# A change to a kernel

A Trainium2 kernel in Tile for eight cores. Each change is traced through the code before it is run; then its result is given, and at the end why.

## The inputs

From the reference program:

~~~python
D_MODEL = 1024
BATCH = 1
SEQ = 512
DEPTH = 1
RET_HEADS = 4
RET_DK = 128
RET_DV = D_MODEL // RET_HEADS
GDN_HEADS = 4
GDN_DK = 128
GDN_DV = D_MODEL // GDN_HEADS
CHUNK = 64
CONV_K = 4
N_GROUPS = 4
EXPERTS_PER_GROUP = 4
TOP_K = 2
D_FF_EXPERT = 512
ROPE_BASE = 10000.0
NORM_EPS = 1e-6
L2_EPS = 1e-6
N_MOD = 6
RET_QK = RET_HEADS * RET_DK
RET_V = RET_HEADS * RET_DV
GDN_QK = GDN_HEADS * GDN_DK
GDN_V = GDN_HEADS * GDN_DV
IN_WIDTHS = (RET_QK, RET_QK, RET_V, RET_V, GDN_QK, GDN_QK, GDN_V, GDN_V, GDN_HEADS, GDN_HEADS, D_MODEL, D_MODEL)
D_IN = sum(IN_WIDTHS)
F32 = jnp.float32
kernel_name = 'hybrid_retention_gdn_hmoe_block'
_drawn_inputs = setup_float32
def setup_float32(seed: int = 0) -> dict:
    key = jax.random.key(0)
    ks = jax.random.split(key, 20)
    L, G, E, F = DEPTH, N_GROUPS, EXPERTS_PER_GROUP, D_FF_EXPERT
    def nrm(k, shape, scale):
        return jax.random.normal(k, shape, F32) * scale
    dt = jnp.exp(jax.random.uniform(ks[8], (L, GDN_HEADS), F32, math.log(1e-3), math.log(1e-1)))
    return {
        'x': nrm(ks[0], (BATCH, SEQ, D_MODEL), 1.0),
        'c': nrm(ks[1], (BATCH, D_MODEL), 1.0),
        'mod_w': nrm(ks[2], (L, D_MODEL, N_MOD * D_MODEL), 0.5 * D_MODEL ** -0.5),
        'mod_b': nrm(ks[3], (L, N_MOD * D_MODEL), 0.02),
        'norm_mix_w': 1.0 + nrm(ks[4], (L, D_MODEL), 0.02),
        'w_in': nrm(ks[5], (L, D_MODEL, D_IN), D_MODEL ** -0.5),
        'gdn_conv_w': nrm(ks[6], (L, CONV_K, 2 * GDN_QK + GDN_V), CONV_K ** -0.5),
        'gdn_a_log': jnp.log(jax.random.uniform(ks[7], (L, GDN_HEADS), F32, 1.0, 16.0)),
        'gdn_dt_bias': dt + jnp.log(-jnp.expm1(-dt)),
        'gdn_norm_w': 1.0 + nrm(ks[9], (L, GDN_DV), 0.02),
        'w_out': nrm(ks[10], (L, D_MODEL, D_MODEL), D_MODEL ** -0.5),
        'norm_ffn_w': 1.0 + nrm(ks[11], (L, D_MODEL), 0.02),
        'w_group': nrm(ks[12], (L, D_MODEL, G), D_MODEL ** -0.5),
        'b_group': nrm(ks[13], (L, G), 0.01),
        'w_router': nrm(ks[14], (L, D_MODEL, G * E), D_MODEL ** -0.5),
        'b_router': nrm(ks[15], (L, G, E), 0.01),
        'w_gate': nrm(ks[16], (L, G, E, D_MODEL, F), D_MODEL ** -0.5),
        'w_up': nrm(ks[17], (L, G, E, D_MODEL, F), D_MODEL ** -0.5),
        'w_down': nrm(ks[18], (L, G, E, F, D_MODEL), F ** -0.5),
        'norm_out_w': 1.0 + nrm(ks[19], (D_MODEL,), 0.02),
    }
def setup_float32(seed=0):
    import zlib
    import numpy as np
    out = dict(_drawn_inputs(seed))
    spreads = {}
    factors = {'mod_b': 2.874,
     'norm_mix_w': 6.74,
     'gdn_norm_w': 8.0,
     'norm_ffn_w': 5.133,
     'b_group': 8.0,
     'b_router': 56.727,
     'norm_out_w': 7.823}
    for name, (base, spread) in spreads.items():
        noise = np.random.default_rng([zlib.crc32(name.encode()), seed]).standard_normal(out[name].shape)
        drawn = base * np.exp(spread * noise) if base else spread * noise
        out[name] = jnp.asarray(drawn.astype(out[name].dtype))
    for name, factor in factors.items():
        out[name] = (out[name] * factor).astype(out[name].dtype)
    return out
def setup_inputs():
    return {k: jnp.asarray(v).astype(jnp.bfloat16) for k, v in setup_float32(0).items()}
~~~

## The kernel

This version passes the check below. Parts that the changes do not touch are left out, as marked.

~~~python
import ml_dtypes
import numpy as np
import concourse.tile as tile
from concourse import mybir, bass
from concourse.kernels.custom_comms.mesh import (
    tile_mesh_allgather_device,
    tile_mesh_alltoall_device,
)
BF = mybir.dt.bfloat16
F32 = mybir.dt.float32
F16 = mybir.dt.float16
AF = mybir.ActivationFunctionType
ALU = mybir.AluOpType
AX = mybir.AxisListType
G8 = [list(range(8))]
T, D, DT = 512, 1024, 8
EPS = 1e-6
RS = 2.0 ** -6
NEG = -1e30
LN10 = float(np.log(1024.0))
OFF = dict(rq=0, rk=512, rv=1024, rg=2048, gq=3072, gk=3584, gv=4096, gz=5120, ga=6144, gb=6148, gta=6152, gtb=7176)
def input_shard_spec():
    c = ("core_a", "core_b", "hbm")
    return {
        "c": (None, c),
        "mod_w": (None, c, None),
        "w_gate": (None, None, None, None, None),
    }
def _tables():
    k = np.arange(128)
    perm = np.zeros((128, 128))
    perm[(k + 64) % 128, k] = 1.0
    i, j = k[None, :], k[:, None]
    bd = ((i // 16) == (j // 16)).astype(np.float64)
    half = 64
    invf = (1.0 / (np.float32(10000.0) ** (np.arange(half, dtype=np.float32) / np.float32(half)))).astype(np.float32)
    ang = (np.arange(T, dtype=np.float32)[:, None] * invf[None, :]).astype(np.float32).astype(np.float64)
    cos = np.tile(np.cos(ang).T, (2, 1))
    sin = np.concatenate([-np.sin(ang).T, np.sin(ang).T], 0)
    x = np.arange(T)[None, :]
    dm = []
    for h in range(4):
# ... lines 43 to 45 left out
    t["f16"] = np.concatenate([np.eye(128), perm, bd, 1.0 - bd, np.tile(1.0 + k[None, :], (128, 1))], 1).astype(np.float16)
    t["rope"] = np.concatenate([cos, sin], 1).astype(np.float16)
    t["bf"] = np.concatenate([np.eye(128), np.where(i > j, 0.0, NEG), np.where(i >= j, 0.0, NEG)], 1).astype(ml_dtypes.bfloat16)
    tp = np.concatenate([3 * np.arange(16) + b for b in range(3)] + [48 + np.arange(16)])
    pm = np.zeros((128, 64))
    pm[tp, np.arange(64)] = 1.0
    t["bf"] = np.concatenate([t["bf"], pm.astype(ml_dtypes.bfloat16)], 1)
    t["f32"] = np.concatenate([np.eye(128), (j <= i), ((i // 2) == (j // 2))], 1).astype(np.float32)
    t["dm"] = np.concatenate(dm, 0).astype(np.float16)
    t["oh"] = np.eye(4).astype(np.float32)
    return t
def kernel(tc, ins, outs):
    nc = tc.nc
    SP = nc.sync
    tabs = {n: nc.inline_tensor(a, name="tab_" + n) for n, a in _tables().items()}
    cm = tc.tile_pool(name="const", bufs=1)
    cp = cm.__enter__()
    ent = [cm]
    def pool(name, bufs=1, space=None):
        kw = {} if space is None else dict(space=space)
        m = tc.tile_pool(name=name, bufs=bufs, **kw)
        p = m.__enter__()
        ent.append(m)
        return p
    p1m = tc.tile_pool(name="ph1", bufs=1)
    p1 = p1m.__enter__()
    p0m = tc.tile_pool(name="ph0", bufs=1)
    p0 = p0m.__enter__()
    pw_ = [p1]
    cur = [cp]
    def tl(shape, dt, name):
        return cur[0].tile(shape, dt, name=name)
    PP = pool("psp", 2, bass.MemoryType.PSUM)
    PG = pool("psg", 4, bass.MemoryType.PSUM)
    PS = pool("pss", 2, bass.MemoryType.PSUM)
    def mm(out, lhsT, rhs, start=True, stop=True):
        return nc.tensor.matmul(out, lhsT, rhs, start=start, stop=stop)
    def pp():
        return PP.tile([128, 512], F32, name="pp")
    def pg():
        return PG.tile([128, 512], F32, name="pg")
    def psm():
        return PS.tile([128, 512], F32, name="pss")
    ET = mybir.EngineType
    def warm(n, w=512):
        p = psm()
        for i in range(n):
            mm(p[:, 0:w], wz[:, 0:128], wz[:].unsqueeze(1).to_broadcast([128, w // 128, 128]))
    order = tc.manual_schedule(engines={ET.Activation, ET.SP, ET.PE, ET.DVE})
    order.__enter__()
    nc.scalar.preload_act_table_set("natural_log_exp_and_others")
    wz = tl([128, 128], BF, "wz")
    nc.vector.memset(wz[:], 0.0)
    xs = p0.tile([128, 4, D], BF, name="xs")
    for i in range(4):
        nc.scalar.dma_start(out=xs[:, i, :], in_=ins["x"][0, i * 128:(i + 1) * 128, :])
    ccol = tl([128, 1], BF, "ccol")
    SP.dma_start(out=ccol[:], in_=ins["c"][:, :].rearrange("o p -> p o"))
    c16 = tl([128, 640], F16, "c16")
    nc.gpsimd.dma_start(out=c16[:, 0:128], in_=tabs["f16"][:, 0:128])
    id16, perm, bd1, nbd1, iota = (c16[:, q * 128:(q + 1) * 128] for q in range(5))
    mw = p1.tile([128, 6144], BF, name="mw")
    SP.dma_start(out=mw[:, 0:2048], in_=ins["mod_w"][0, :, 0:2048])
    pid = SP.partition_id()
    hid = SP.snap(pid // 2)
    jid = SP.snap(pid % 2)
    cbf = tl([128, 448], BF, "cbf")
    SP.dma_start(out=cbf[:], in_=tabs["bf"][:, :])
    idbf, mst, mca = (cbf[:, q * 128:(q + 1) * 128] for q in range(3))
    SP.dma_start(out=c16[:, 128:640], in_=tabs["f16"][:, 128:640])
    vrow = tl([73, 128], BF, "vrow")
    SP.dma_start(out=vrow[0:48, :], in_=ins["mod_b"][0].rearrange("(r p) -> r p", p=128))
    SP.dma_start(out=vrow[48:56, :], in_=ins["norm_mix_w"][0].rearrange("(r p) -> r p", p=128))
    SP.dma_start(out=vrow[56:64, :], in_=ins["norm_ffn_w"][0].rearrange("(r p) -> r p", p=128))
    SP.dma_start(out=vrow[64:72, :], in_=ins["norm_out_w"][:].rearrange("(r p) -> r p", p=128))
    SP.dma_start(out=vrow[72:73, :], in_=ins["gdn_norm_w"][0:1, bass.ds(SP.snap(jid * 128), 128)])
    W = {}
    def wload(n, perv):
        t = pw_[0].tile([128, DT, 128], BF, name="w_" + n)
        off = (pid * 128 + OFF[n]) if perv else (hid * 128 + OFF[n])
        SP.dma_start(out=t[:], in_=ins["w_in"][0, :, bass.ds(SP.snap(off), 128)].rearrange("(a p) c -> p a c", p=128))
        W[n] = t
    wload("gk", False)
    wab = tl([128, DT, 8], BF, "wab")
    SP.dma_start(out=wab[:], in_=ins["w_in"][0, :, 6144:6152].rearrange("(a p) c -> p a c", p=128))
    dtb = tl([128, 8], BF, "dtb")
    nc.gpsimd.memset(dtb[:], 0.0)
    nc.gpsimd.dma_start(out=dtb[:, 0:4], in_=ins["gdn_dt_bias"][0:1, :].to_broadcast([128, 4]))
    alg = tl([128, 4], BF, "alg")
    nc.gpsimd.dma_start(out=alg[:], in_=ins["gdn_a_log"][0:1, :].to_broadcast([128, 4]))
    ohh = tl([128, 4], F32, "ohh")
    SP.dma_start(out=ohh[:], in_=tabs["oh"][bass.ds(hid, 1), :].to_broadcast([128, 4]))
    cw = ins["gdn_conv_w"]
    crow = tl([12, 128], BF, "crow")
    for i, off in ((0, hid * 128), (1, hid * 128 + 512), (2, pid * 128 + 1024)):
        SP.dma_start(out=crow[4 * i:4 * i + 4, :], in_=cw[0, :, bass.ds(SP.snap(off), 128)])
    wload("gq", False)
    wload("gv", True)
    c32 = tl([128, 384], F32, "c32")
    SP.dma_start(out=c32[:], in_=tabs["f32"][:, :])
    id32, triu, pairm = (c32[:, q * 128:(q + 1) * 128] for q in range(3))
    wload("gz", True)
    wload("gtb", True)
    u01 = tl([128, 128], BF, "u01")
    nc.vector.tensor_scalar(u01[:], mst, 0.0, None, op0=ALU.is_ge)
    epst = tl([128, 1], F32, "epst")
    nc.vector.memset(epst[:], EPS)
    onesb = tl([128, 128], BF, "onesb")
    nc.gpsimd.memset(onesb[:], 1.0)
    ones32 = tl([128, 128], F32, "ones32")
    nc.gpsimd.memset(ones32[:], 1.0)
    sg8 = tl([128, 8], F32, "sg8")
    nc.gpsimd.memset(sg8[:, 0:4], 1.0)
    nc.gpsimd.memset(sg8[:, 4:8], -1.0)
    e0 = tl([128, 1], F32, "e0")
    nc.vector.tensor_scalar(e0[:], ccol[:], -80.0, None, op0=ALU.max)
    nc.scalar.activation(e0[:], e0[:], AF.Exp, scale=-1.0)
    nc.vector.tensor_scalar(e0[:], e0[:], 1.0, None, op0=ALU.add)
    nc.vector.reciprocal(e0[:], e0[:])
    sc = tl([128, 1], F16, "sc")
    nc.vector.tensor_mul(sc[:], e0[:], ccol[:])
    def modsend(lo, n, nm):
        pm = psm()
        for q in range(n):
            mm(pm[:, q:q + 1], mw[:, (lo + q) * 128:(lo + q + 1) * 128], sc[:])
        part = cp.tile([128, n], F32, name="mp" + nm)
        nc.scalar.activation(part[:], pm[:, 0:n], AF.Copy)
        allp = cp.tile([128, 8, n], F32, name="ma" + nm)
        tile_mesh_allgather_device(tc, allp[:], part[:], "R p f -> S p R f", replica_groups=G8)
        return allp
    def modrecv(allp, lo, n, nm):
        m = cp.tile([128, n], F32, name="mod" + nm)
        nc.vector.tensor_reduce(out=m[:], in_=allp[:].rearrange("p r f -> p f r"), axis=AX.X, op=ALU.add)
        nc.vector.tensor_add(m[:], m[:], vcol[:, lo:lo + n])
        return m
    cur[0] = p1
    ss = tl([128, 4], F32, "ss")
    sqj = p0.tile([128, D], BF, name="sqj")
    sqk = p0.tile([128, D], BF, name="sqk")
    xh = p0.tile([128, 4, D], F16, name="xh")
    rstd = tl([128, 4], F32, "rstd")
    ssx = tl([128, 2], F32, "ssx")
    def ssq3():
        nc.scalar.activation(sqj[:, 0:512], xs[:, 3, 0:512], AF.Square, accum_out=ssx[:, 0:1])
        nc.vector.scalar_tensor_tensor(sqk[:, 0:512], xs[:, 3, 512:1024], 1.0, xs[:, 3, 512:1024], op0=ALU.mult, op1=ALU.mult, accum_out=ssx[:, 1:2])
        nc.vector.tensor_add(ss[:, 3:4], ssx[:, 0:1], ssx[:, 1:2])
    def ssq(i):
        if i % 2 == 0:
            nc.scalar.activation(sqj[:], xs[:, i, :], AF.Square, accum_out=ss[:, i:i + 1])
        else:
            nc.vector.scalar_tensor_tensor(sqk[:], xs[:, i, :], 1.0, xs[:, i, :], op0=ALU.mult, op1=ALU.mult, accum_out=ss[:, i:i + 1])
    def xnorm(i):
        nc.scalar.activation(rstd[:, i:i + 2], ss[:, i:i + 2], AF.Ln, scale=1.0 / D, bias=epst[:])
        nc.scalar.activation(rstd[:, i:i + 2], rstd[:, i:i + 2], AF.Exp, scale=-0.5)
        for u in (i, i + 1):
            nc.vector.tensor_scalar(xh[:, u, :], xs[:, u, :], rstd[:, u:u + 1], None, op0=ALU.mult)
    warm(10)
    ssq(0)
    mra = modsend(0, 16, "a")
# ... lines 205 to 207 left out
    ssq3()
    warm(18)
    nc.scalar.activation(rstd[:, 2:4], ss[:, 2:4], AF.Ln, scale=1.0 / D, bias=epst[:])
    nc.scalar.activation(rstd[:, 2:4], rstd[:, 2:4], AF.Exp, scale=-0.5)
    m1 = cp.tile([128, 16], F32, name="moda")
    nc.vector.tensor_reduce(out=m1[:], in_=mra[:].rearrange("p r f -> p f r"), axis=AX.X, op=ALU.add)
    for u in (2, 3):
        nc.vector.tensor_scalar(xh[:, u, :], xs[:, u, :], rstd[:, u:u + 1], None, op0=ALU.mult)
    pv = psm()
    pvb = pv[:].bitcast(BF)
    nc.tensor.transpose(pvb[:, 0:73], vrow[0:73, :], idbf[0:73, 0:73])
    vcol = cp.tile([128, 73], F32, name="vcol")
    nc.scalar.activation(vcol[:], pvb[:, 0:73], AF.Copy)
    gnw = vcol[:, 72:73]
    vNO = cp.tile([128, 4, 48, 2], BF, name="vNO")
    nc.gpsimd.tensor_copy(vNO[:], vcol[:, 64:72].rearrange("p (h q) -> p q h", q=4).unsqueeze(2).to_broadcast([128, 4, 48, 2]))
    nc.vector.tensor_add(m1[:], m1[:], vcol[:, 0:16])
    amod = tl([128, 8], F32, "amod")
    nc.vector.scalar_tensor_tensor(amod[:], m1[:, 8:16], 1.0, vcol[:, 48:56], op0=ALU.add, op1=ALU.mult)
    xmT = tl([128, DT, T], F16, "xmT")
    for d2 in range(4):
# ... lines 229 to 233 left out
        for q in range(2):
            d = 2 * d2 + q
            if d % 2 == 0 or d == 7:
                nc.vector.tensor_scalar(xmT[:, d, :], pxv[:, q * 512:(q + 1) * 512], amod[:, d:d + 1], m1[:, d:d + 1], op0=ALU.mult, op1=ALU.add)
            else:
                nc.scalar.activation(xmT[:, d, :], pxv[:, q * 512:(q + 1) * 512], AF.Identity, scale=amod[:, d:d + 1], bias=m1[:, d:d + 1])
    p0m.__exit__(None, None, None)
    p3m = tc.tile_pool(name="ph3", bufs=1)
    pw_[0] = p3m.__enter__()
    cur[0] = cp
    wload("rk", False)
    wload("rq", False)
    rope = cp.tile([128, 2, 512], F16, name="rope")
    SP.dma_start(out=rope[:], in_=tabs["rope"][:, :].rearrange("p (a t) -> p a t", a=2))
    cos, sin = rope[:, 0, :], rope[:, 1, :]
    wload("rg", True)
    wload("gta", True)
    wload("rv", True)
    dmh = tl([128, T], F16, "dmh")
    SP.dma_start(out=dmh[:], in_=tabs["dm"][bass.ds(SP.snap(hid * 128), 128), :])
# ... lines 254 to 281 left out
    def mkdiag(a):
        for i in range(4):
            nc.vector.tensor_scalar(diag[:, a, i, :], id16[:], ccv[:, a * 4 + i:a * 4 + i + 1], None, op0=ALU.mult)
    def projh(n, p, hf):
        for k in range(4 * hf, 4 * hf + 4):
            mm(p[:], W[n][:, k, :], xmT[:, k, :], start=(k == 0), stop=(k == DT - 1))
    def projT(n):
        p = pp()
        projh(n, p, 0)
        projh(n, p, 1)
        return p
    raws = {}
    for n in ("gk", "gq", "gv"):
        r = tl([128, T + 4], F16, "raw" + n)
        nc.gpsimd.memset(r[:, 0:4], 0.0)
        raws[n] = r
    def conv(a, n):
        cpz = pp()
        for i in range(4):
            mm(cpz[:], diag[:, a, i, :], raws[n][:, 1 + i:1 + i + T], start=(i == 0), stop=(i == 3))
        return cpz
    p = projT("gk")
    nc.scalar.activation(raws["gk"][:, 4:], p[:], AF.Copy)
# ... lines 305 to 312 left out
    xabs = tl([128, 4, 8], F32, "xabs")
    nc.vector.scalar_tensor_tensor(xabs[:], xab[:], -1.0, xab[:], op0=ALU.mult, op1=ALU.max)
    lnl = tl([128, 4, 8], F32, "lnl")
    ea = tl([128, 4], F32, "ea")
# ... lines 317 to 321 left out
    nc.vector.tensor_mul(ea[:], ea[:], ohh[:])
    nc.vector.tensor_scalar(ea[:], ea[:], -1.0, None, op0=ALU.mult)
    nohh = tl([128, 4], F32, "nohh")
    nc.vector.tensor_scalar(nohh[:], ohh[:], -1.0, None, op0=ALU.mult)
    sp = tl([128, 4, 8], F32, "sp")
    spa = tl([128, 4, 8], F32, "spa")
    ld = tl([128, 4], F32, "ld")
    lb = tl([128, 4], F32, "lb")
    nc.vector.scalar_tensor_tensor(sp[:], xab[:], 0.0, lnl[:], op0=ALU.max, op1=ALU.add)
    nc.vector.tensor_tensor(spa[:, :, 0:4], sp[:, :, 0:4], ea[:].unsqueeze(1).to_broadcast([128, 4, 4]), op=ALU.mult)
    nc.vector.tensor_reduce(out=ld[:], in_=spa[:, :, 0:4], axis=AX.X, op=ALU.add)
    nc.vector.tensor_tensor(spa[:, :, 4:8], sp[:, :, 4:8], nohh[:].unsqueeze(1).to_broadcast([128, 4, 4]), op=ALU.mult)
    nc.vector.tensor_reduce(out=lb[:], in_=spa[:, :, 4:8], axis=AX.X, op=ALU.add)
    nc.vector.tensor_copy(raws["gq"][:, 4:], p[:])
    pgc = psm()
# ... lines 337 to 346 left out
    cK = tl([128, 4], F32, "cK")
    nc.vector.tensor_scalar(cK[:], g[:, 0:4], -1.0, None, op0=ALU.mult)
    nc.vector.tensor_sub(cols[:, 1, :], g[:, 4:8], g[:, 0:4])
    nc.vector.tensor_copy(cols[:, 2, :], lb[:])
# ... lines 351 to 358 left out
    pks = pg()
    mm(pks[:], onesb[:], ksq[:])
    nc.vector.tensor_mul(qsq[:], qT[:], qT[:])
    pRA = pg()
    for n in range(4):
        s = slice(n * 128, (n + 1) * 128)
        mm(pRA[:, s], cols[:, 0, n:n + 1].to_broadcast([128, 128]), id32[:], True, False)
        mm(pRA[:, s], idbf[:], mst[:], False, True)
    pqs = pg()
    mm(pqs[:], onesb[:], qsq[:])
    knr = tl([128, T], F16, "knr")
    knl = tl([128, T], F32, "knl")
# ... lines 371 to 383 left out
    U = tl([128, T], F16, "U")
# ... lines 385 to 389 left out
    for n in range(4):
        s = slice(n * 128, (n + 1) * 128)
        mm(pRQ2[:, s], g[:, n:n + 1].to_broadcast([128, 128]), id32[:], True, False)
        mm(pRQ2[:, s], idbf[:], mca[:], False, True)
    pt = pg()
    ptv = pt[:].bitcast(F16)
    for n in range(4):
        s = slice(n * 128, (n + 1) * 128)
        nc.tensor.transpose(ptv[:, s], U[:, s], id16[:])
    r4 = lambda t: t.rearrange("p (n t) -> p n t", n=4)
    b4 = lambda t: t.unsqueeze(1).to_broadcast([128, 4, 128])
    Ub = tl([128, T], F16, "Ub")
    nc.vector.tensor_tensor(r4(Ub[:]), r4(U[:]), b4(bd1), op=ALU.mult)
# ... lines 403 to 411 left out
    def bc4(col):
        return col.unsqueeze(2).to_broadcast([128, 4, 128])
    id4 = b4(id16)
    def prod(l, r):
        p = pg()
        for n in range(4):
            s = slice(n * 128, (n + 1) * 128)
            mm(p[:, s], l[:, s], r[:, s])
        return p
    def ev(p, name, eng):
        t = tl([128, T], F16, name)
        if eng == "a":
            nc.scalar.activation(t[:], p[:], AF.Copy)
        else:
            nc.vector.tensor_copy(t[:], p[:])
        return t
    def evadd(p, o, name):
        t = tl([128, T], F16, name)
        nc.vector.tensor_tensor(t[:], p[:], o[:], op=ALU.add)
        return t
    IU = tl([128, T], F16, "IU")
    nc.gpsimd.tensor_tensor(r4(IU[:]), r4(Ub[:]), id4, op=ALU.add)
    eI = tl([128, 4, 128], F16, "eI")
    nc.gpsimd.tensor_tensor(eI[:], id4, bc4(ecol[:, 3, :]), op=ALU.mult)
    ro = {}
    fs = {}
    def f_rope(n, hf):
        if hf == 0:
            fs[n] = pp()
        projh(n, fs[n], hf)
        if hf == 1:
            r = tl([128, T], F16, "rr")
            nc.scalar.activation(r[:], fs[n][:], AF.Copy, scale=1.0 if n == "rk" else 128.0 ** -0.5 * RS)
            fs[n + "r"] = r
    def f_rope2(n):
        r = fs[n + "r"]
        p2 = pp()
        mm(p2[:], perm[:], r[:])
        t1 = tl([128, T], F16, "t1")
        nc.vector.tensor_mul(t1[:], r[:], cos[:])
        t2 = tl([128, T], F16, "t2")
        nc.vector.tensor_tensor(t2[:], p2[:], sin[:], op=ALU.mult)
        o = tl([128, T], F16, "ro" + n)
        nc.vector.tensor_add(o[:], t1[:], t2[:])
        ro[n] = o
    rv = tl([128, 4, 128], F16, "rv")
    def f_rv(hf):
        if hf == 0:
            fs["rv"] = pp()
        pv2 = fs["rv"]
        for i in (2 * hf, 2 * hf + 1):
            for k in range(DT):
                mm(pv2[:, i * 128:(i + 1) * 128], xmT[:, k, i * 128:(i + 1) * 128], W["rv"][:, k, :], start=(k == 0), stop=(k == DT - 1))
        if hf == 1:
            nc.scalar.activation(rv[:], pv2[:].rearrange("p (n t) -> p n t", n=4), AF.Copy)
    sd = []
    def f_score(J):
        w = T - 128 * J
        ps = pp()
        mm(ps[:, 0:w], ro["rk"][:, J * 128:(J + 1) * 128], ro["rq"][:, J * 128:])
        t = tl([128, w], F16, f"sd{J}")
        nc.vector.tensor_tensor(t[:], ps[:, 0:w], dmh[:, 0:w], op=ALU.mult)
        sd.append(t)
    def f_por():
        por = psm()
        for J in range(4):
            mm(por[:, J * 128:], rv[:, J, :], sd[J][:], start=(J == 0), stop=(J == 3))
        fs["por"] = por
    def f_gate(n, nm, hf):
        if hf == 0:
            fs[n] = pp()
        projh(n, fs[n], hf)
        if hf == 1:
            z = tl([128, T], F16, "z0" if n in ("gz", "rg") else "z1")
            if n in ("gz", "rg"):
                nc.scalar.activation(z[:], fs[n][:], AF.Silu)
                fs["z" + nm] = z
            else:
                nc.scalar.activation(z[:], fs[n][:], AF.Tanh, scale=0.5)
                gg = tl([128, T], F16, "gg" + nm)
# ... lines 492 to 494 left out
    def stats(p, nm):
        pay = tl([128, 8, 96], F32, "pay" + nm)
        pays[nm] = pay
        sq = ksq if nm == "B" else qsq
        nc.scalar.activation(sq[:], p[:], AF.Square)
        pq = pg()
        mm(pq[:], onesb[:], sq[:])
        return pq
    def stats2(pq, nm):
        nc.scalar.activation(pays[nm][:, :, 32:96], pq[:].rearrange("p (s t) -> p s t", s=8), AF.Copy)
    def send(p, gg, scal, nm):
        nc.vector.scalar_tensor_tensor(pays[nm][:].bitcast(F16)[:, :, 0:64], p[:].rearrange("p (s t) -> p s t", s=8), scal, gg[:].rearrange("p (s t) -> p s t", s=8), op0=ALU.mult, op1=ALU.mult)
        rec = cp.tile([128, 8, 96], F32, name="rec" + nm)
        tile_mesh_alltoall_device(tc, rec[:], pays[nm][:], replica_groups=G8)
        return rec
    def f_set6():
        nc.scalar.preload_act_table_set("natural_log_exp_and_others")
    def f_mod():
        fs["mrb"] = modsend(16, 32, "b")
    fills = [
        lambda: f_gate("gz", "B", 0), lambda: f_gate("gz", "B", 1),
        lambda: f_gate("gtb", "B", 0), lambda: f_gate("gtb", "B", 1),
        lambda: f_rope("rk", 0), lambda: (f_rope("rk", 1), f_mod()),
        lambda: f_rope("rq", 0), lambda: (f_rope2("rk"), f_rope("rq", 1)),
        lambda: f_gate("rg", "A", 0), lambda: (f_rope2("rq"), f_gate("rg", "A", 1)),
        lambda: f_gate("gta", "A", 0), lambda: f_gate("gta", "A", 1),
        lambda: f_rv(0), lambda: f_rv(1),
        lambda: (f_score(0), f_score(1)), lambda: (f_score(2), f_score(3)),
        lambda: f_por(),
    ]
    def fill(n=1):
        for _ in range(n):
            if fills:
                fills.pop(0)()
# ... lines 529 to 558 left out
    XDT = evadd(prod(V8, P2T), P2T, "XDT")
# ... lines 560 to 565 left out
    YT = ev(prod(Wf, XDT), "YT", "v")
    Y = ev(pY, "Y", "a")
    nc.vector.tensor_tensor(kv[:, :, 0:128], ktm, bc4(ecol[:, 0, :]), op=ALU.mult)
    IYT = tl([128, T], F16, "IYT")
    nc.gpsimd.tensor_tensor(r4(IYT[:]), r4(YT[:]), id4, op=ALU.add)
    fill()
    pY2 = prod(YT, Y)
# ... lines 573 to 580 left out
    Z = tl([128, 4, 256], F16, "Z")
    for hf in range(2):
# ... lines 583 to 587 left out
    QT = evadd(prod(Y4, Q1T), Q1T, "QT")
    fill()
    WU = tl([128, 4, 256], F16, "WU")
    for hf in range(2):
# ... lines 592 to 595 left out
        if hf == 0:
            nc.vector.tensor_copy(WU[:, 0:2, :], pz[:].rearrange("p (n t) -> p n t", n=2))
        else:
            nc.scalar.activation(WU[:, 2:4, :], pz[:].rearrange("p (n t) -> p n t", n=2), AF.Copy)
    pw = pg()
# ... lines 601 to 606 left out
    S = tl([128, 4, 128], F16, "S")
# ... lines 608 to 613 left out
    MT = tl([128, 4, 128], F16, "MT")
# ... lines 615 to 623 left out
    for n in (2, 3):
        pS = pg()
        mm(pS[:, 0:128], kg[:, n - 1, :], WU[:, n - 1, 128:256], True, False)
        mm(pS[:, 0:128], MT[:, n - 1, :], S[:, n - 1, :], False, True)
        nc.vector.tensor_copy(S[:, n, :], pS[:, 0:128])
        if n == 2:
# ... lines 630 to 633 left out
    for n in (1, 2, 3):
        s = slice(n * 128, (n + 1) * 128)
        mm(pvn[:, s], QT[:, s], Z[:, n, 128:256], True, False)
        mm(pvn[:, s], wTn[:, s], S[:, n, :], False, True)
    nc.vector.tensor_copy(vn[:, 1:4, :], pvn[:, 128:512].rearrange("p (n t) -> p n t", n=3))
    fill()
    po = pg()
    for n in range(4):
        s = slice(n * 128, (n + 1) * 128)
        v = WU[:, 0, 128:256] if n == 0 else vn[:, n, :]
        if n > 0:
            mm(po[:, s], S[:, n, :], qg[:, s], True, False)
        mm(po[:, s], v, qk[:, s], n == 0, True)
    def rfac1(rec, nm):
        sv = rec[:, :, 32:96].rearrange("p (h j) t -> p h j t", j=2)
        r = cp.tile([128, 4, 64], F32, name="rf" + nm)
        nc.vector.tensor_tensor(r[:], sv[:, :, 0, :], sv[:, :, 1, :], op=ALU.add)
        return r
    rhs_ = {}
    def rfac2(r, eps, sc2, nm):
        epr = cp.tile([128, 1], F32, name="epr" + nm)
        nc.gpsimd.memset(epr[:], 256.0 * eps * sc2)
        nc.scalar.activation(r[:], r[:], AF.Ln, scale=sc2, bias=epr[:])
        rh = cp.tile([128, 4, 64], F16, name="rh" + nm)
        nc.scalar.activation(rh[:], r[:], AF.Exp, scale=-0.5)
        rhs_[nm] = rh
    def rfac3(rec, nm):
        m = cp.tile([128, 8, 64], F16, name="mf" + nm)
        nc.vector.tensor_tensor(m[:].rearrange("p (h j) t -> p h j t", j=2), rec[:].bitcast(F16)[:, :, 0:64].rearrange("p (h j) t -> p h j t", j=2), rhs_[nm][:].unsqueeze(2).to_broadcast([128, 4, 2, 64]), op=ALU.mult)
        return m
    nwh = tl([128, 1], F32, "nwh")
    nc.vector.tensor_scalar(nwh[:], gnw[:], 8.0, None, op0=ALU.mult)
    pqB = stats(po, "B")
    fill()
    stats2(pqB, "B")
    recB = send(po, fs["ggB"], nwh[:], "B")
    while len(fills) > 3:
        fill()
    f_set6()
    fill()
    rB = rfac1(recB, "B")
    rfac2(rB, EPS * 128.0, 1.0, "B")
    fill()
    mB = rfac3(recB, "B")
    fill()
    pqA = stats(fs["por"], "A")
    stats2(pqA, "A")
    recA = send(fs["por"], fs["ggA"], 8.0 / 512, "A")
    cur[0] = cp
    pxo = psm()
    pxob = pxo[:].bitcast(BF)
    for d in range(DT):
        nc.tensor.transpose(pxob[:, d * 64:(d + 1) * 64], xo[:, d * 128:(d + 1) * 128], idbf[0:64, 0:64])
    xoT = tl([128, 8, 64], BF, "xoT")
    nc.vector.tensor_copy(xoT[:], pxob[:, 0:512].rearrange("p (d t) -> p d t", d=8))
    wr = tl([128, DT, 20], F32, "wr")
    nc.vector.tensor_copy(wr[:], wrb[:])
    m2 = modrecv(fs["mrb"], 16, 32, "b")
    af = tl([128, 8], F32, "af")
    nc.vector.scalar_tensor_tensor(af[:], m2[:, 16:24], 1.0, vcol[:, 56:64], op0=ALU.add, op1=ALU.mult)
    waf = tl([128, DT, 20], F32, "waf")
    nc.vector.tensor_tensor(waf[:], wr[:], af[:].unsqueeze(2).to_broadcast([128, 8, 20]), op=ALU.mult)
    gfh = tl([128, 8], F16, "gfh")
    nc.vector.tensor_copy(gfh[:], m2[:, 24:32])
    phh = [pp(), pp()]
    for d in range(DT):
        for r in range(8):
            mm(phh[d // 4][:, (d % 4) * 64:(d % 4 + 1) * 64], wo[:, r, d * 128:(d + 1) * 128], mB[:, r, :], start=(d % 4 == 0 and r == 0), stop=False)
    rA = rfac1(recA, "A")
    rfac2(rA, EPS * RS * RS, 2.0 ** -18, "A")
    pbr = psm()
    for d in range(DT):
        mm(pbr[0:64, 0:20], m2[:, 8 + d:9 + d].to_broadcast([128, 64]), wr[:, d, :], start=(d == 0), stop=(d == DT - 1))
    pgf = []
    for q in range(2):
        p = pg()
        pgf.append(p)
        for d in range(4):
            mm(p[:, d * 128:(d + 1) * 128], gfh[:, 4 * q + d:4 * q + d + 1].to_broadcast([128, 128]), id16)
    pNO = pg()
    for q in range(4):
        mm(pNO[0:96, q * 128:(q + 1) * 128], vNO[:, q, :, :].rearrange("p t h -> p (t h)"), idbf)
    mA = rfac3(recA, "A")
    GFr = tl([128, D], F16, "GFr")
    NO = tl([96, 512], F32, "NO")
    brs = tl([64, 20], F32, "brs")
    nc.vector.tensor_tensor(brs[:], pbr[0:64, 0:20], brb[:], op=ALU.add)
    p3m.__exit__(None, None, None)
    p1m.__exit__(None, None, None)
    p2m = tc.tile_pool(name="ph2", bufs=1)
    cur[0] = p2m.__enter__()
# ... lines 725 to 731 left out
    hT = cp.tile([128, 8, 64], F32, name="hT")
# ... lines 733 to 735 left out
    for q in range(2):
        for d in range(4 * q, 4 * q + 4):
            for r in range(8):
                mm(phh[q][:, (d % 4) * 64:(d % 4 + 1) * 64], wo[:, r, d * 128:(d + 1) * 128], mA[:, r, :], start=False, stop=(d % 4 == 3 and r == 7))
        for d in range(4 * q, 4 * q + 4):
            nc.vector.scalar_tensor_tensor(hT[:, d, :], phh[q][:, (d % 4) * 64:(d % 4 + 1) * 64], m2[:, d:d + 1], xoT[:, d, :], op0=ALU.mult, op1=ALU.add)
            if d % 2 == 1:
                nc.scalar.activation(hsq[:, d - 1:d + 1, :], hT[:, d - 1:d + 1, :], AF.Square)
    for d in range(DT):
        mm(phs[:, 0:64], onesb[:], hsq[:, d, :], start=(d == 0), stop=(d == DT - 1))
    for d in range(DT):
        mm(pl[0:64, 0:20], hT[:, d, :], waf[:, d, :], start=(d == 0), stop=(d == DT - 1))
    psc = psm()
    for d in range(DT):
        mm(psc[0:64, 0:1], hsq[:, d, :], onesb[:, 0:1], start=(d == 0), stop=(d == DT - 1))
    hr = tl([128, 64], F32, "hr")
    nc.scalar.activation(hr[:], phs[:, 0:64], AF.Ln, scale=1.0 / D, bias=epst[:])
    nc.scalar.activation(hr[:], hr[:], AF.Exp, scale=-0.5)
    def b64(col):
        return col.unsqueeze(2).to_broadcast([128, 8, 64])
    hc = tl([64, 1], F32, "hc")
    for q in range(2):
# ... lines 758 to 776 left out
    for h in range(2):
        nc.gpsimd.tensor_copy(hv[:, :, :, h], hT[:, 4 * h:4 * h + 4, :])
    PL = [(0, 96), (96, 128)]
    def hrows(c):
        py = pg()
        lo, hi = PL[c]
        for q in range(4):
            mm(py[0:hi - lo, q * 128:(q + 1) * 128], hv[:, q, :, :].rearrange("p t h -> p (t h)")[:, lo:hi], id16, start=(q == 0), stop=False)
        return py
    py0 = hrows(0)
    py1 = hrows(1)
    lg = tl([64, 20], F32, "lg")
    nc.vector.scalar_tensor_tensor(lg[:], pl[0:64, 0:20], hc[:], brs[:], op0=ALU.mult, op1=ALU.add)
    gm = tl([64, 1], F32, "gm")
    nc.vector.tensor_reduce(out=gm[:], in_=lg[:, 0:4], axis=AX.X, op=ALU.max)
    ngm = tl([64, 1], F32, "ngm")
    nc.vector.tensor_scalar(ngm[:], gm[:], -1.0, None, op0=ALU.mult)
    eg = tl([64, 4], F32, "eg")
    gs = tl([64, 1], F32, "gs")
# ... lines 796 to 800 left out
    mlf = ml[:].rearrange("p g e -> p (g e)")
    m8 = tl([64, 8], F32, "m8")
    nc.vector.max(m8[:], mlf)
    nm1 = tl([64, 1], F32, "nm1")
    nc.vector.tensor_scalar(nm1[:], m8[:, 0:1], -1.0, None, op0=ALU.mult)
    ex = tl([64, 16], F32, "ex")
    nc.scalar.activation(ex[:], mlf, AF.Exp, bias=nm1[:])
    nc.scalar.preload_act_table_set("silu_and_others")
    den = tl([64, 1], F32, "den")
    cmb = tl([64, 16], F32, "cmb")
    nc.vector.scalar_tensor_tensor(cmb[:], mlf, m8[:, 1:2], ex[:], op0=ALU.is_ge, op1=ALU.mult, accum_out=den[:])
    nc.vector.tensor_mul(den[:], den[:], gs[:])
    nc.vector.reciprocal(den[:], den[:])
    cmbb = tl([64, 16], BF, "cmbb")
    nc.vector.tensor_scalar(cmbb[:], cmb[:], den[:], None, op0=ALU.mult)
    xtok = tl([128, 4, D], BF, "xtok")
    def xtrans(n):
        p = pg() if n % 2 else pp()
        pb = p[:].bitcast(BF)
        for q in range(2):
            for d in range(4):
                k = 4 * q + d
                nc.tensor.transpose(pb[:, k * 128:(k + 1) * 128], xfa[q][:, d, 2 * n:2 * n + 2, :].rearrange("p r t -> p (r t)"), idbf)
        if n % 2:
            nc.vector.tensor_copy(xtok[:, n, :], pb[:, 0:1024])
        else:
            nc.scalar.activation(xtok[:, n, :], pb[:, 0:1024], AF.Copy)
    pct = psm()
    mm(pct[0:16, 0:64], cmbb[:], cbf[0:64, 384:448])
    cpay = tl([16, 64], BF, "cpay")
    nc.vector.tensor_copy(cpay[:], pct[0:16, 0:64])
    crec = tl([2, 8, 64], BF, "crec")
    tile_mesh_alltoall_device(tc, crec[:], cpay[:], "R (S e) t -> S e R t", replica_groups=G8)
    for n in range(4):
        xtrans(n)
    warm(14)
    pcc = psm()
    pccb = pcc[:].bitcast(BF)
    for n in range(4):
        nc.tensor.transpose(pccb[:, 2 * n:2 * n + 2], crec[:, 2 * n:2 * n + 2, :].rearrange("e r t -> e (r t)"), idbf[0:2, 0:2])
    Mk = tl([128, 4, 2], BF, "Mk")
    nc.vector.tensor_scalar(Mk[:].rearrange("p n e -> p (n e)"), pccb[:, 0:8], 0.0, None, op0=ALU.is_gt)
    ccol2 = tl([128, 8], F32, "ccol2")
    nc.vector.tensor_copy(ccol2[:], pccb[:, 0:8])
    ppos = psm()
    mm(ppos[:, 0:8], u01[:], Mk[:].rearrange("p n e -> p (n e)"), True, False)
    for n in range(3):
        mm(ppos[:, 2 * n + 2:8], onesb[:], Mk[:, n, :].unsqueeze(1).to_broadcast([128, 3 - n, 2]), False, n == 2)
    posm = tl([128, 8], F32, "posm")
    nc.vector.scalar_tensor_tensor(posm[:], ppos[:, 0:8], 1.0, Mk[:].rearrange("p n e -> p (n e)"), op0=ALU.add, op1=ALU.mult)
    Sel = tl([128, 4, 2, 128], BF, "Sel")
    SelW = tl([128, 4, 2, 128], BF, "SelW")
    SelWT = tl([128, 2, 4, 8, 16], BF, "SelWT")
    xg = tl([128, DT, 2, 128], BF, "xg")
    actt = tl([128, 2, 4, 128], BF, "actt")
    yy = tl([128, 2, D], BF, "yy")
    yb0 = tl([128, 6, 512], BF, "yb0")
    yb1 = tl([128, 2, 512], BF, "yb1")
    def epass(c0, C, first):
        pos = posm
        if c0:
            pos = tl([128, 8], F32, f"pos{c0}")
            nc.vector.tensor_scalar(pos[:], posm[:], -float(c0), None, op0=ALU.add)
        for n in range(4):
            for e in range(2):
                nc.vector.tensor_scalar(Sel[:, n, e, 0:C], iota[:, 0:C], pos[:, 2 * n + e:2 * n + e + 1], None, op0=ALU.is_equal)
        for n in range(4):
            for e in range(2):
                nc.gpsimd.tensor_scalar(SelW[:, n, e, 0:C], iota[:, 0:C], pos[:, 2 * n + e:2 * n + e + 1], ccol2[:, 2 * n + e:2 * n + e + 1], op0=ALU.is_equal, op1=ALU.mult)
        for k2 in range(4):
            p = pg() if k2 % 2 else pp()
            for q in range(2):
                k = 2 * k2 + q
                for n in range(4):
                    mm(p[:, q * 2 * C:(q + 1) * 2 * C], xtok[:, n, k * 128:(k + 1) * 128], Sel[:, n, :, 0:C], start=(n == 0), stop=(n == 3))
            pv_ = p[:, 0:4 * C].rearrange("p (q e c) -> p q e c", q=2, e=2)
            if k2 % 2:
                nc.vector.tensor_copy(xg[:, 2 * k2:2 * k2 + 2, :, 0:C], pv_)
            else:
                nc.scalar.activation(xg[:, 2 * k2:2 * k2 + 2, :, 0:C], pv_, AF.Copy)
        for e in range(2):
            pgt, put = pp(), pg()
            for p, w in ((pgt, wg), (put, wu)):
                for f in range(4):
                    for k in range(DT):
                        mm(p[:, f * C:(f + 1) * C], w[e][:, k, f * 128:(f + 1) * 128], xg[:, k, e, 0:C], start=(k == 0), stop=(k == DT - 1))
            sgt = tl([128, 512], BF, f"sgt{e}{c0}")
            nc.scalar.activation(sgt[:, 0:4 * C], pgt[:, 0:4 * C], AF.Silu)
            nc.vector.tensor_tensor(actt[:, e, :, 0:C], put[:, 0:4 * C].rearrange("p (f c) -> p f c", f=4), sgt[:, 0:4 * C].rearrange("p (f c) -> p f c", f=4), op=ALU.mult)
        for e in range(2):
            p = psm()
            pb = p[:].bitcast(BF)
            for n in range(4):
                nc.tensor.transpose(pb[0:C, n * 128:(n + 1) * 128], SelW[:, n, e, 0:C], idbf)
            nc.scalar.activation(SelWT[0:C, e].rearrange("c v r a -> c r v a"), pb[0:C, 0:512].rearrange("c (r v a) -> c r v a", r=8, v=4), AF.Copy)
        for e in range(2):
            for hf in range(2):
                p = pp() if hf else pg()
                for f in range(4):
                    mm(p[0:C, :], actt[:, e, f, 0:C], wd[e][:, f, hf * 512:(hf + 1) * 512], start=(f == 0), stop=(f == 3))
                nc.vector.tensor_tensor(yy[0:C, e, hf * 512:(hf + 1) * 512], p[0:C, :], GFr[0:C, hf * 512:(hf + 1) * 512], op=ALU.mult)
    def scat(b, hf, C, first):
        yb = yb1 if b == 3 else yb0
        p = pp() if hf else pg()
        for e in range(2):
            mm(p[:], SelWT[0:C, e, b].rearrange("c r a -> c (r a)"), yy[0:C, e, hf * 512:(hf + 1) * 512], start=(e == 0), stop=(e == 1))
        o = yb[:, (b % 3) * 2 + hf, :]
        if not first:
            nc.vector.tensor_tensor(o, p[:], o, op=ALU.add)
        elif hf:
            nc.scalar.activation(o, p[:], AF.Copy)
        else:
            nc.vector.tensor_copy(o, p[:])
    epass(0, 128, True)
    for b in range(4):
        for hf in range(2):
            scat(b, hf, 128, True)
    epass(128, 64, False)
    for b in range(4):
        for hf in range(2):
            scat(b, hf, 64, False)
    nc.scalar.preload_act_table_set("natural_log_exp_and_others")
    ov = outs[0][0].rearrange("s d -> (s d)").rearrange("(r p f) -> p r f", r=8, f=512)
    def ysend(c, yb):
        yr = tl([PL[c][1] - PL[c][0], 8, 512], BF, f"yr{c}")
        tile_mesh_alltoall_device(tc, yr[:], yb[:], "R (S a) u c -> S (a u) R c", replica_groups=G8)
        return yr
    def ysum(c, yr, py):
        n = PL[c][1] - PL[c][0]
        for r in range(8):
            mm(py[0:n, :], idbf[0:n, 0:n], yr[:, r, :], start=False, stop=(r == 7))
    def final(c, py):
        n = PL[c][1] - PL[c][0]
        fsq = tl([n, 512], BF, f"fsq{c}")
        fs_ = tl([n, 1], F32, f"fs{c}")
        nc.scalar.activation(fsq[:], py[0:n, :], AF.Square, accum_out=fs_[:])
        pf = psm()
        mm(pf[0:n, 0:1], pairm[0:n, 0:n], fs_[:])
        fr = tl([n, 1], F32, f"fr{c}")
        nc.scalar.activation(fr[:], pf[0:n, 0:1], AF.Ln, scale=1.0 / D, bias=epst[0:n, :])
        nc.scalar.activation(fr[:], fr[:], AF.Exp, scale=-0.5)
        fo = tl([n, 512], BF, f"fo{c}")
        nc.vector.scalar_tensor_tensor(fo[:], py[0:n, :], fr[:], NO[0:n, :], op0=ALU.mult, op1=ALU.mult)
        oa = tl([n, 8, 512], BF, f"oa{c}")
        tile_mesh_allgather_device(tc, oa[:], fo[:], "R p f -> S p R f", replica_groups=G8)
        return oa
    yr0 = ysend(0, yb0)
    yr1 = ysend(1, yb1)
    ysum(0, yr0, py0)
    warm(2)
    oa0 = final(0, py0)
    warm(3)
    SP.dma_start(out=ov[0:48, :, :], in_=oa0[0:48, :, :])
    SP.dma_start(out=ov[48:96, :, :], in_=oa0[48:96, :, :])
    ysum(1, yr1, py1)
    oa1 = final(1, py1)
    SP.dma_start(out=ov[96:112, :, :], in_=oa1[0:16, :, :])
    nc.scalar.dma_start(out=ov[112:128, :, :], in_=oa1[16:32, :, :])
    order.__exit__(None, None, None)
    for m in reversed(ent):
        m.__exit__(None, None, None)
~~~

## The check

Each version is built for the chip and then run in the instruction-level simulator with its race detector on. The run must end, and the outputs must be finite and agree with the reference within bounds. A version can fail by a data race, a semaphore race, a deadlock, NaN or inf, wrong values, a read of memory that it has not written, or a refusal by the build. The simulator fills memory that was never written with NaN and refuses most reads of bytes that still belong to an earlier tile. Tile gives a tile its slot at its first write; tiles of one tag take their slots in the order in which the code first writes them, while other ready work may be reordered; a deadlock over slots is found when the kernel is built. The race detector takes semaphore waits and drains, with what follows from them, as order. Queue order serves between TensorE's matmuls and transposes, except in the row-tile case below; on another engine it does not order a compute instruction's write after an earlier compute instruction's read, whatever the distance. It also counts as data races, when nothing orders them, two engines on one PSUM bank and 32-partition quadrant, reads included; two matmuls from different row tiles of one tiling mode into one bank and quadrant; and two Pool instructions in which different Q7 cores both read or both write the same 16 partitions, the cores being counted from each operand's start partition. A wait on an engine's compute instruction covers its earlier compute instructions. Most reads of SBUF or PSUM bytes last written under another tensor's name are refused, padding included.

## Change 1, to the kernel above

~~~diff
--- before.py
+++ after.py
@@ -80,12 +80,19 @@
     PS = pool("pss", 2, bass.MemoryType.PSUM)
     def mm(out, lhsT, rhs, start=True, stop=True):
         return nc.tensor.matmul(out, lhsT, rhs, start=start, stop=stop)
+    def pp0():
+        return PP.tile([128, 512], F32, name="pp")
+    def pg0():
+        return PG.tile([128, 512], F32, name="pg")
+    def psm0():
+        return PS.tile([128, 512], F32, name="pss")
+    alc = [pp0, pg0, psm0]
     def pp():
-        return PP.tile([128, 512], F32, name="pp")
+        return alc[0]()
     def pg():
-        return PG.tile([128, 512], F32, name="pg")
+        return alc[1]()
     def psm():
-        return PS.tile([128, 512], F32, name="pss")
+        return alc[2]()
     ET = mybir.EngineType
     def warm(n, w=512):
         p = psm()
@@ -146,8 +153,6 @@
     id32, triu, pairm = (c32[:, q * 128:(q + 1) * 128] for q in range(3))
     wload("gz", True)
     wload("gtb", True)
-    u01 = tl([128, 128], BF, "u01")
-    nc.vector.tensor_scalar(u01[:], mst, 0.0, None, op0=ALU.is_ge)
     epst = tl([128, 1], F32, "epst")
     nc.vector.memset(epst[:], EPS)
     onesb = tl([128, 128], BF, "onesb")
@@ -680,6 +685,8 @@
     stats2(pqA, "A")
     recA = send(fs["por"], fs["ggA"], 8.0 / 512, "A")
     cur[0] = cp
+    u01 = tl([128, 128], BF, "u01")
+    nc.vector.tensor_scalar(u01[:], mst, 0.0, None, op0=ALU.is_ge)
     pxo = psm()
     pxob = pxo[:].bitcast(BF)
     for d in range(DT):
@@ -833,7 +840,7 @@
     tile_mesh_alltoall_device(tc, crec[:], cpay[:], "R (S e) t -> S e R t", replica_groups=G8)
     for n in range(4):
         xtrans(n)
-    warm(14)
+    warm(2)
     pcc = psm()
     pccb = pcc[:].bitcast(BF)
     for n in range(4):
@@ -846,7 +853,13 @@
     mm(ppos[:, 0:8], u01[:], Mk[:].rearrange("p n e -> p (n e)"), True, False)
     for n in range(3):
         mm(ppos[:, 2 * n + 2:8], onesb[:], Mk[:, n, :].unsqueeze(1).to_broadcast([128, 3 - n, 2]), False, n == 2)
+    for n in range(4):
+        mm(ppos[:, 8:10], onesb[:], Mk[:, n, :], n == 0, n == 3)
     posm = tl([128, 8], F32, "posm")
+    posk = tl([128, 8], F32, "posk")
+    sgts = [tl([128, 512], BF, f"sgt{e}") for e in range(2)]
+    cmx = tl([1, 1], F32, "cmx")
+    cnt = tl([1, 1], mybir.dt.int32, "cnt")
     nc.vector.scalar_tensor_tensor(posm[:], ppos[:, 0:8], 1.0, Mk[:].rearrange("p n e -> p (n e)"), op0=ALU.add, op1=ALU.mult)
     Sel = tl([128, 4, 2, 128], BF, "Sel")
     SelW = tl([128, 4, 2, 128], BF, "SelW")
@@ -859,14 +872,17 @@
     def epass(c0, C, first):
         pos = posm
         if c0:
-            pos = tl([128, 8], F32, f"pos{c0}")
+            pos = posk
             nc.vector.tensor_scalar(pos[:], posm[:], -float(c0), None, op0=ALU.add)
         for n in range(4):
             for e in range(2):
                 nc.vector.tensor_scalar(Sel[:, n, e, 0:C], iota[:, 0:C], pos[:, 2 * n + e:2 * n + e + 1], None, op0=ALU.is_equal)
+        if first:
+            nc.vector.tensor_reduce(out=cmx[:], in_=ppos[0:1, 8:10], axis=AX.X, op=ALU.max)
+            nc.vector.tensor_copy(cnt[:], cmx[:])
         for n in range(4):
             for e in range(2):
-                nc.gpsimd.tensor_scalar(SelW[:, n, e, 0:C], iota[:, 0:C], pos[:, 2 * n + e:2 * n + e + 1], ccol2[:, 2 * n + e:2 * n + e + 1], op0=ALU.is_equal, op1=ALU.mult)
+                nc.vector.tensor_scalar(SelW[:, n, e, 0:C], iota[:, 0:C], pos[:, 2 * n + e:2 * n + e + 1], ccol2[:, 2 * n + e:2 * n + e + 1], op0=ALU.is_equal, op1=ALU.mult)
         for k2 in range(4):
             p = pg() if k2 % 2 else pp()
             for q in range(2):
@@ -884,7 +900,7 @@
                 for f in range(4):
                     for k in range(DT):
                         mm(p[:, f * C:(f + 1) * C], w[e][:, k, f * 128:(f + 1) * 128], xg[:, k, e, 0:C], start=(k == 0), stop=(k == DT - 1))
-            sgt = tl([128, 512], BF, f"sgt{e}{c0}")
+            sgt = sgts[e]
             nc.scalar.activation(sgt[:, 0:4 * C], pgt[:, 0:4 * C], AF.Silu)
             nc.vector.tensor_tensor(actt[:, e, :, 0:C], put[:, 0:4 * C].rearrange("p (f c) -> p f c", f=4), sgt[:, 0:4 * C].rearrange("p (f c) -> p f c", f=4), op=ALU.mult)
         for e in range(2):
@@ -911,14 +927,28 @@
             nc.scalar.activation(o, p[:], AF.Copy)
         else:
             nc.vector.tensor_copy(o, p[:])
+    def scats(C, first):
+        for b in range(4):
+            for hf in range(2):
+                scat(b, hf, C, first)
     epass(0, 128, True)
-    for b in range(4):
-        for hf in range(2):
-            scat(b, hf, 128, True)
-    epass(128, 64, False)
-    for b in range(4):
-        for hf in range(2):
-            scat(b, hf, 64, False)
+    scats(128, True)
+    ct = [0, 0, 0]
+    def rot(i):
+        ct[i] += 1
+        return bk[i][ct[i] % 2]
+    nmax = nc.values_load(cnt[0:1, 0:1], min_val=0, max_val=512)
+    bk = [[pp0(), pp0()], [pg0(), pg0()], [psm0(), psm0()]]
+    alc[:] = [lambda: rot(0), lambda: rot(1), lambda: rot(2)]
+    with tc.If(nmax > 128):
+        epass(128, 64, False)
+        scats(64, False)
+        with tc.If(nmax > 192):
+            for c0 in (192, 320, 448):
+                C = 64 if c0 == 448 else 128
+                epass(c0, C, False)
+                scats(C, False)
+    alc[:] = [pp0, pg0, psm0]
     nc.scalar.preload_act_table_set("natural_log_exp_and_others")
     ov = outs[0][0].rearrange("s d -> (s d)").rearrange("(r p f) -> p r f", r=8, f=512)
     def ysend(c, yb):
~~~

### Trace

1. The hunks in order.
 - `pp`/`pg`/`psm` become calls through the list `alc`; tags "pp" (2 slots), "pg" (4) and "pss" (2) are unchanged.
 - `u01` (128x128 BF, pool `cp`) moves from the start to after `recA = send(...)`.
 - `warm(14)` becomes `warm(2)`, with one "pss" tile as before.
 - Four matmuls are added into `ppos[:, 8:10]`; new tiles are `posk`, `sgts`, `cmx`, `cnt`.
 - `epass` uses `posk`, gets the `cmx`/`cnt` reduction when `first`, and moves SelW from Pool to DVE.
 - `sgt` becomes `sgts[e]`, shared by passes.
 - The second pass goes under `tc.If(nmax > 128)`; a nested If holds passes at 192, 320, 448. Six PSUM tiles `bk` replace fresh allocations there.

2. `u01`: who writes and reads? `tensor_scalar(u01[:], mst, 0.0, ..., is_ge)` now runs just after `cur[0] = cp`, so it is still a `cp` tile. `mst` is a slice of `cbf`, loaded at the start, in `cp` and still used later as `idbf`. The only printed reader is `mm(ppos[:, 0:8], u01[:], ...)`, far after the new write. Order between the DVE write and the PE read comes from a tracked dependency. Closed.

3. `ppos`. The group on columns 0:8 opens with start on all 8 columns, then n=0 adds to 2:8, n=1 to 4:8, n=2 to 6:8 with stop. The new group follows on 8:10 in the same bank: n=0 has start. Does this spoil columns 0:8? The Trainium skill's PSUM page says `first_mm` clears the bits over the whole bank, not the data, and that only a later matmul without it would then overwrite. No later matmul touches 0:8, so the sums stay. For 8:10, n=0 overwrites and sets the bits; n=1, 2, 3 add. Result: for each of the two experts, the total of `Mk` over 4x128 tokens, in every row. Values are at most 512, exact in fp32. Closed.

4. `ppos` against DVE. `posm` reads columns 0:8 and `cmx` reads 8:10 from the bank that PE writes. Both reads are coded after all eight matmuls, and the same-tile dependency makes DVE wait. The slot: "pss" has 2. The sequence is `pcc`, `ppos`, then the two transpose tiles of `epass(0, ...)`. The first takes `pcc`'s slot, the second needs `ppos` released, whose last reader is the `cmx` reduce. On DVE that reduce stands after the Sel loop and before SelW, needing nothing from PE beyond `ppos`. No cycle.

5. `cmx`, `cnt`. `tensor_reduce(out=cmx[:], in_=ppos[0:1, 8:10], axis=AX.X, op=max)`: one PSUM input, free axis, fp32 out, legal. `tensor_copy(cnt[:], cmx[:])` converts an integral fp32 to int32 in SBUF. The read after write on DVE needs a semaphore, since the skill's VectorE page says the drain does not make it safe; the tracked dependency supplies it. `values_load(cnt[0:1, 0:1], 0, 512)` reads a written tile, and the range holds 0 to 512.

6. SelW on DVE. Input `iota` is F16 SBUF, the two pointer scalars `pos` and `ccol2` are both F32, so the equal-dtype rule holds; output is BF SBUF, all starting at partition 0. `ccol2` is written before `epass`. PE reads SelW in the transposes after gate and up, later in both orders, so no circle between DVE and PE. The arithmetic is the same as on Pool. With it gone, the conditional body has no Pool instruction.

7. `sgts[e]` and `posk`. In pass 0, ACT writes `sgts[0]` over 512 columns and DVE reads them. In the pass at 128, C=64, ACT writes columns 0:256 and DVE reads 0:256 only. The write after read is cross-engine and tracked. `posk` is written by DVE before Sel reads it in each pass. In the nested passes its rewrite follows DVE reads that Tile records. Four 1 KiB sgt tiles become two, so space falls.

8. The rotation in the If. `bk` comes from two calls per tag; slots come at first write. "pg": `py0` and `py1` stay live for `ysum`, leaving 2 of 4, which is what `bk[1]` needs. "pp": 2 of 2; the scat tiles of pass 0 are evacuated by coded reads before. "pss": 2 of 2; `ppos` and the transpose tiles are done. Does `rot` writing index 1 first matter? `ct` goes to 1, so `bk[i][1]` is written first, then `[0]`; the slots follow write order, so neither waits on the other. Trips: k2=0 pp[1], k2=1 pg[1], k2=2 pp[0], k2=3 pg[0]; e=0 pp[1], pg[1]; e=1 pp[0], pg[0]; the transposes psm[1], psm[0]; down products pg[1], pp[1], pg[0], pp[0]; then scat alternates. Each reuse overwrites with start after the reader of the previous use, a write after read on the same tile that Tile orders. No use needs two tiles of one tag alive beyond two. Closed.

9. Could a stale region be read in a rotated tile? Reads cover `p[:, 0:4 * C]`, `pb[0:C, 0:512]`, `p[0:C, :]` and full `p[:]` in scat, each written in that use. SelWT, yy and actt are likewise confined to 0:C. After the If, `alc[:]` returns to fresh tiles, and `warm`, `final` take "pss" slots that `bk[2]` has released.

10. Values. Pass 0 covers positions 1..128; the If covers 129..192, then 193..320, 321..448, 449..512 through shifts 192, 320, 448 with C 128, 128, 64. Positions are `posm` minus c0, matched by iota 1..C; zero positions go negative and match nothing. Skipping the pass when max count is at most 128 omits only zero additions. `yb0`/`yb1` are fully written by pass 0, so a skipped branch leaves defined bytes.

11. Does divergence between cores hurt the collectives? `ysend`, `final` and the `crec` exchange are all outside the If, so each core issues each once. Inside, ACT runs Silu and Copy; `preload_act_table_set("silu_and_others")` comes before and the log set is preloaded afterwards. The waits after a skipped branch are Tile's, as all semaphores are; the Trainium skill does not say how it balances them. `_tables` is partly left out, but its tables are unchanged.

12. Weighing: no fault has followed from any step. The riskiest new access is the `bk` tiles first written in the conditional body beside the live `py0`/`py1`, closed by `bk = [[pp0(), pp0()], [pg0(), pg0()], [psm0(), psm0()]]`, whose counts equal the free slots. What remains is the builder's handling of a runtime If within a manual schedule. The forecast is that it passes.

Verdict before the run: it passes the check (chance of passing: 77 in 100).

### Result

The version passed the check.

## Why change 1 passed

A near version deadlocked:

~~~text
concourse.bass_interp.DeadlockException: Deadlock detected!
Tile pg_1708 (needed by I-1680, BassTileConditionalBlock from kernel.py::930) is waiting for a slot of tag 'pg' (without tag= or offset=, a tile's tag is its name) of pool 'psg' (bufs=4); only 2 of that tag's slots are held (by pg_1279, pg_1284), but this control-flow block can't start until as many are free as its body uses.
If the tiles on a line above must be live at the same time, raise bufs= for their tag or give some of them another tag.
Core 0, ins I-2726, InstLoadActFuncSet from kernel.py::938 deadlocked waiting for instruction I-1680, BassTileConditionalBlock from kernel.py::930 to start in instruction I-2726
[cut]
~~~

From that version to this one:

~~~diff
--- before.py
+++ after.py
@@ -81,10 +81,17 @@
     def mm(out, lhsT, rhs, start=True, stop=True):
         return nc.tensor.matmul(out, lhsT, rhs, start=start, stop=stop)
+    def pp0():
+        return PP.tile([128, 512], F32, name="pp")
+    def pg0():
+        return PG.tile([128, 512], F32, name="pg")
+    def psm0():
+        return PS.tile([128, 512], F32, name="pss")
+    alc = [pp0, pg0, psm0]
     def pp():
-        return PP.tile([128, 512], F32, name="pp")
+        return alc[0]()
     def pg():
-        return PG.tile([128, 512], F32, name="pg")
+        return alc[1]()
     def psm():
-        return PS.tile([128, 512], F32, name="pss")
+        return alc[2]()
     ET = mybir.EngineType
     def warm(n, w=512):
@@ -927,5 +934,11 @@
     epass(0, 128, True)
     scats(128, True)
+    ct = [0, 0, 0]
+    def rot(i):
+        ct[i] += 1
+        return bk[i][ct[i] % 2]
     nmax = nc.values_load(cnt[0:1, 0:1], min_val=0, max_val=512)
+    bk = [[pp0(), pp0()], [pg0(), pg0()], [psm0(), psm0()]]
+    alc[:] = [lambda: rot(0), lambda: rot(1), lambda: rot(2)]
     with tc.If(nmax > 128):
         epass(128, 64, False)
@@ -936,4 +949,5 @@
                 epass(c0, C, False)
                 scats(C, False)
+    alc[:] = [pp0, pg0, psm0]
     nc.scalar.preload_act_table_set("natural_log_exp_and_others")
     ov = outs[0][0].rearrange("s d -> (s d)").rearrange("(r p f) -> p r f", r=8, f=512)
~~~

The riskiest place is the PSUM demand of the body under `with tc.If(nmax > 128):`. By the message, a control-flow block cannot start until as many slots of a tag are free as its body uses; that rule comes from the message, not from a skill page. In the near version each `pg()` in the body made a fresh tile of tag 'pg' (bufs=4). `py0` and `py1`, opened by `hrows` and accumulated into by `ysum` after the block, are likely the two held tiles, pg_1279 and pg_1284. Two slots stayed free, the body's many tiles counted as more, and the block waited; `nc.scalar.preload_act_table_set(...)` behind it waited too.

The line that prevents this is `bk = [[pp0(), pp0()], [pg0(), pg0()], [psm0(), psm0()]]`, with `alc[:]` set to the `rot` lambdas: the body now uses two tiles per tag, which are reused by alternation. Two 'pg' slots are free beside `py0` and `py1`; "pp" and "pss" have bufs=2, and their earlier tiles end before the block. Each reuse starts with a matmul or transpose that overwrites, after the previous readers, which Tile orders. `alc[:] = [pp0, pg0, psm0]` restores fresh tiles afterwards. Such a deadlock yields no program.

On a chip. No chip run of this version is shown, and a pass in the simulator leaves that open.

The trace in hindsight. Step 8 decided it: live `py0`/`py1`, two free "pg" slots, two `bk` tiles per tag. It counted slots correctly, without the rule that the block needs the slots of the tiles first written in its body free at its start. Step 7 holds in "Four 1 KiB sgt tiles become two, so space falls": before, the c0=128 pass had its own pair, so the sgt space falls by 2 KiB per partition; `posk` replaces the equal tile `pos128`, and `cmx` and `cnt` hold one element each. Step 10's ranges hold too: the printed `1.0 + k` in `_tables` gives the iota that starts at 1. The pass settles step 12's doubt about If inside a manual schedule.

To carry over. When a Tile body moves under a runtime If while outer tiles that it does not use hold some of a tag's slots, count the tiles of that tag first written in its body, also those used one after another, against the slots left free, since the block then starts only when that many are free.
